# A change to a kernel

A Trainium2 kernel in raw Bass. Each change is traced through the code before it is run; then its result is given, and at the end why.

## The inputs

From the reference program:

~~~python
D_MODEL = 1024
BATCH = 1
SEQ = 128
DEPTH = 2
DEC_BATCH = 1
DEC_SEQ = 512
PAST_LEN = 128
GRID_W = 64
D_HYENA = 512
HYENA_ORDER = 2
HYENA_POS_BANDS = 16
HYENA_POS_DIM = 1 + 2 * HYENA_POS_BANDS
HYENA_FILTER_HIDDEN = 64
HYENA_WINDOW_SHIFT = 0.05
N_HEADS = 8
N_KV_HEADS = 2
HEAD_DIM = 64
ATT_Q = N_HEADS * HEAD_DIM
ATT_KV = N_KV_HEADS * HEAD_DIM
Q_BLOCK = 128
ROPE_THETA = 10000.0
D_SCONV = 512
N_BRANCH = 3
N_EXPERTS = 16
EXPERT_FF = 512
CAPACITY_FACTOR = 2
NORM_EPS = 1e-6
HY_COLS = (HYENA_ORDER + 1) * D_HYENA
ATT_COLS = ATT_Q + 2 * ATT_KV
SC_COLS = 3 * D_SCONV
GATE_COLS = N_BRANCH * D_MODEL
D_IN = HY_COLS + ATT_COLS + SC_COLS + GATE_COLS
F32 = jnp.float32
kernel_name = 'hybrid_diffusion_hyena_gqa_shortconv_ecmoe_step'
~~~

The reference program's inputs, by name, type and shape:

~~~text
x_prompt: float32 [1, 128, 1024]
x_sample: float32 [1, 512, 1024]
cache_k: float32 [1, 2, 128, 2, 64]
cache_v: float32 [1, 2, 128, 2, 64]
c: float32 [1, 1024]
c_ctx: float32 [1024]
mod_w: float32 [2, 1024, 6144]
mod_b: float32 [2, 6144]
norm1_w: float32 [2, 1024]
norm2_w: float32 [2, 1024]
w_in: float32 [2, 1024, 6912]
hy_short_w: float32 [2, 3, 1536]
hy_short_b: float32 [2, 1536]
hy_w1: float32 [2, 33, 64]
hy_b1: float32 [2, 64]
hy_w2: float32 [2, 64, 64]
hy_b2: float32 [2, 64]
hy_w3: float32 [2, 64, 2048]
hy_b3: float32 [2, 2048]
hy_decay: float32 [2, 2048]
hy_bias: float32 [2, 2, 512]
q_norm_w: float32 [2, 64]
k_norm_w: float32 [2, 64]
sc_w: float32 [2, 3, 512]
sc_b: float32 [2, 512]
w_br_a: float32 [2, 512, 1024]
w_br_b: float32 [2, 512, 1024]
w_br_c: float32 [2, 512, 1024]
w_o: float32 [2, 1024, 1024]
router_w: float32 [2, 1024, 16]
exp_w_gate: float32 [2, 16, 1024, 512]
exp_w_up: float32 [2, 16, 1024, 512]
exp_w_down: float32 [2, 16, 512, 1024]
~~~

## The kernel

This version passes the check below. Parts that the changes do not touch are left out, as marked.

~~~python
from contextlib import ExitStack
import concourse.bass as bass
import numpy as np
from concourse import mybir
ACT = mybir.ActivationFunctionType
ALU = mybir.AluOpType
AX = mybir.AxisListType
F32 = mybir.dt.float32
F32R = mybir.dt.float32r
U32 = mybir.dt.uint32
P = 128
D = 1024
KC = D // P
DEPTH = 2
LI, LS = 128, 512
T = LI + LS
NT = T // P
# ... lines 18 to 32 left out
SLOTS = CAP[0] + CAP[1]
# ... lines 34 to 36 left out
N_MOD, N_HY, N_SC, N_QKV, N_GATE, N_BR, N_WO, N_EXP = 24, 6, 6, 3, 12, 6, 4, 96
# ... lines 38 to 45 left out
MODS, LATE = DEPTH * N_MOD, 12
EARLY = MODS - LATE
STREAM = MODS + DEPTH * ITEMS
def place(l, p):
    return EARLY + l * ITEMS + p + (LATE if l or p >= P_BR else 0)
def mod_place(i):
    return i if i < EARLY else EARLY + P_BR + i - EARLY
V_MODB, V_N1, V_N2, V_HYW, V_HYB, V_SCW, V_SCB, NV = 0, 48, 56, 64, 100, 112, 124, 128
PHASES = 3
# ... lines 55 to 57 left out
    for g in range(STREAM):
        x = (g - MODS) % ITEMS - P_EXP if g >= MODS + P_BR else -1
        slot = x % LAP if x >= 0 and x % LAP >= SLOT else g % SLOT
        out.append((slot, counts[slot] + 1, last[slot]))
        counts[slot], last[slot] = counts[slot] + 1, g
    return out
HOMES = homes()
TWO_PI = (6.28125, 0.0019340515136718750, 2 * np.pi - 6.28125 - 0.0019340515136718750)
# ... lines 66 to 72 stand in the diff
        def sb(name, shape):
            return ctx.enter_context(nc.sbuf_tensor(name, shape, F32))
        def sem(name):
            return ctx.enter_context(nc.semaphore(name))
        ring = sb("ring", [P, SLOT, ITEM])
        X = sb("X", [P, KC, T])
# ... lines 79 to 84 stand in the diff
        cfi = sb("cfi", [P, 2, P])
        vec = sb("vec", [P, DEPTH, NV])
        fw = sb("fw", [P, 2 * P + 2])
        rw = sb("rw", [P, KC, NE])
        qkw = sb("qkw", [P, QK])
        cs = sb("cs", [P, KC, 32])
        cond = sb("cond", [P, KC, 2])
        mod = sb("mod", [P, DEPTH, 48, 2])
        ws = sb("ws", [P, DEPTH, 2, KC, 2])
        st5 = sb("st5", [P, NT, 10])
        rst5 = sb("rst5", [P, NT, 10])
        rs = sb("rs", [P, NT])
        mx = sb("mx", [P, 2])
        nb = sb("nb", [P, 2, 2])
        rsum = sb("rsum", [P, 2, 2])
        rinv = sb("rinv", [P, 2, 2])
        pst = sb("pst", [P, 3, 8])
        chosen = ctx.enter_context(nc.sbuf_tensor("chosen", [NE, SLOTS], U32))
        places = sb("places", [NE, SLOTS])
        idx = ctx.enter_context(nc.sbuf_tensor("idx", [SLOTS, NE], U32))
        last_places = sb("last_places", [SLOTS, 1])
        m8 = sb("m8", [NE, 8])
        eps = sb("eps", [P, 1])
        with nc.sbuf_tensor("front_r", [P, FRONT], F32R) as front_r:
            pass
        front = sb("front", [P, FRONT])
        with nc.sbuf_tensor("back_r", [P, BACK_R], F32R) as back_r:
            pass
        back = sb("back", [P, BACK])
        ps = ctx.enter_context(nc.psum_tensor("ps", [P, 8, 512], F32))
        def region(kb, shape, parts=P, r=False):
# ... lines 116 to 122 left out
            v = mem[0:parts, o:o + n]
# ... lines 124 to 149 left out
        sqt, sqs = region(126.25, [2, T]), region(131.5, [T])
# ... lines 151 to 174 left out
        W5 = [region_r(kb, [2, 512]) for kb in (56, 60, 64, 68, 41)]
        NQ5, UPQ = 5, 12
        hidT = (region_r(48, [2, 4, SLOTS]), region_r(51, [2, 4, SLOTS]))
        sg, hid = region(137, [DH], SLOTS), region(139, [DH], SLOTS)
        acc = [region(kb, [D]) for kb in (0, 4, 8, 12, 77)]
        hot = region(134, [T], SLOTS)
        landed = [sem(f"item_landed{s}") for s in range(LAP)]
        item_used = sem("item_used")
# ... lines 183 to 189 stand in the diff
        lay = sem("layer_vectors")
        s_cs, s_csz = sem("silu_cond"), sem("cs_zeroed")
        modrow_sb, modcol_ready, modcol_read = sem("modrow_sb"), sem("modcol_ready"), sem("modcol_read")
        f_stt, f_mm, f_arg, f_sin, f_win, f_winread = sem("f_windowed"), sem("f_mm"), sem("f_arg"), sem("f_sin"), sem("f_win"), sem("f_winread")
        f_ones, f_dec = sem("f_ones"), sem("f_dec")
        f_taps, f_tapsread = sem("f_taps"), sem("f_taps_read")
        k_ready, k_evac = sem("k_ready"), sem("k_evac")
        k_odd, k_first = sem("k_odd_copied"), sem("k_prompt_evac")
        k_stored = [sem(f"k_stored{i}") for i in range(2)]
        s_sq, s_added, s_ms, s_root, s_rt, s_spread, s_xn, s_h = (sem(n) for n in (
            "squares", "squares_added", "mean_square", "root", "rstd_ready", "rstd_spread", "x_normed", "h_ready"))
# ... lines 201 to 226 left out
        gathered = [sem(f"gathered{i}") for i in range(4)]
        numbers_in, hot_ready = sem("numbers_loaded"), sem("hot_ready")
        scattered, yo_free, acc_in, e_xt = sem("scattered"), sem("yo_free"), sem("acc_loaded"), sem("e_xt")
        e_x, e_up, e_silu, e_hid, e_t, e_hidT, e_yev, e_ycev = (sem(n) for n in (
            "e_x", "e_up", "e_silu", "e_hid", "e_t", "e_hidT", "e_yev", "e_ycev"))
        e_xhi, e_xlo = sem("e_x_hi"), sem("e_x_lo")
        e_hlo, e_whi, e_wlo, e_used = sem("e_hidT_lo"), sem("e_weights_hi"), sem("e_weights_lo"), sem("e_quarter_used")
        c_ready, c_read = sem("c_ready"), sem("c_read")
        out_st = sem("out_stored")
        block = ctx.enter_context(nc.Block())
        def apart(eng):
# ... lines 238 to 248 stand in the diff
        def step_mods(n):
            return (6 + n,) if n < 10 else (2 * n - 4, 2 * n - 3)
        def landing(g):
            return 16 * HOMES[g][1]
        def slot_of(g):
            return HOMES[g][0]
        def home(g):
# ... lines 256 to 261 stand in the diff
            return W2[:, u % 2, part, :].rearrange("p (k n) -> p k n", k=kc)
        def half_item(l, u):
            p = P_HY + u // 2
            at = place(l, p)
            w = home(at)
            if P_QKV <= p < P_GATE:
                return at, w[:, 1024 * (u % 2):1024 * (u % 2) + 1024]
# ... lines 269 to 276 left out
        def wait_half_used(eng, l, u):
            if u < UNITS1:
                eng.wait_ge(chunk_ready, l * CHUNKS + half_chunk(u))
            elif u < UNITS1 + 2 * N_BR:
                eng.wait_ge(mg_ready, l * MG + 2 * (u - UNITS1) + 2)
            else:
                eng.wait_ge(mg_ready, l * MG + 24 + u - UNITS1 - 2 * N_BR + 1)
# ... lines 284 to 300 left out
        def wait_spectrum(eng, n):
            if n % 5:
                eng.wait_ge(k_evac, n - n // 5)
            else:
                eng.wait_ge(k_first, n // 5 + 1)
        def wait_chunk_freed(eng, l, c):
            who, n = freed_by(c)
            if who == "act":
                eng.wait_ge(act_freed, l * A_FREED + n)
            else:
                eng.wait_ge(dve_freed, l * 8 + n)
# ... lines 312 to 320 left out
        def wait_chunk(eng, l, c):
            n = c + 1 if c < 24 else 24 + 4 * ((c - 24) // 3) + 2 + (c - 24) % 3
            eng.wait_ge(chunk_ready, l * CHUNKS + n)
        @block.sync
        def _(sp):
            def load(g):
                if HOMES[g][2] is not None:
                    sp.wait_ge(item_used, HOMES[g][2] + 1)
                sp.dma_start(home(g), a["stream"][g]).then_inc(landed[slot_of(g)], 16)
            for l in range(DEPTH):
                first = place(l, P_EXP)
                for g in range(place(l, 0) if l else 0, first):
                    load(g)
                for x in range(LAP):
                    if x == SLOT:
# ... lines 336 to 341 stand in the diff
                        sp.wait_ge(item_used, lap * LAP + (first + x - LAP + 1))
                        sp.dma_start(home(first + x), a["stream"][lap * LAP + (first + x)])\
                            .then_inc(landed[slot_of(first + x)], 16)
            for m in range(KC):
                sp.wait_ge(c_read, (DEPTH - 1) * 8 + m + 1)
                sp.dma_start(a["y"][:, m, :], X[:, m, :]).then_inc(out_st, 16)
            sp.wait_ge(out_st, 16 * KC)
        @block.gpsimd
        def _(pool):
            pool.dma_start(tneg[:], a["tneg"]).then_inc(tneg_in, 16)
# ... lines 352 to 358 stand in the diff
                pool.drain().then_inc(sg_free, 1)
            pool.drain().then_inc(yo_free, 1)
            for n in range(20):
                l, o, u = n // 10, n // 5 % 2, n % 5
                wait_spectrum(pool, n)
                apart(pool)
                kt, r = (u - 1) // 2, (u - 1) % 2
                dst = a["kspec"][l, o, 1 + 2 * kt:3 + 2 * kt, r] if u else a["kspec"][l, o, 0]
                pool.dma_start(dst.rearrange("i p n -> p i n"), kout[:, n % 2]).then_inc(k_stored[n % 2], 16)
# ... lines 368 to 374 stand in the diff
                        pool.wait_ge(sg_ready, l * 24 + g * 2 + (i + 5))
                        apart(pool)
                        pool.dma_start(a["gates"][g * 2 + i], sgb[:, i, :]).then_inc(sg_stored[i], 16)
                        pool.wait_ge(sg_stored[i], l * 192 + g * 16 + 16)
                        apart(pool)
                        pool.drain().then_inc(sg_free, 1)
                with pool.Fori(0, 7) as g:
                    store_gates(g)
                pool.wait_ge(prep_done, l + 1)
                apart(pool)
# ... lines 385 to 391 left out
                apart(pool)
# ... lines 393 to 396 left out
                apart(pool)
# ... lines 398 to 400 left out
                apart(pool)
# ... lines 402 to 405 left out
                apart(pool)
# ... lines 407 to 409 left out
                apart(pool)
                load_spectrum(1)
                end_phase(pool, l, 1)
                for n in range(24):
                    half, br, m = n // 12, n % 12 // 4, n % 4
                    if n >= 4:
                        pool.wait_ge(mg_read, l * MG + n - 3)
                        apart(pool)
                    pool.dma_start(sgin[:, n % 4, :], a["gates"][8 * br + 4 * half + m]).then_inc(sg_in[n % 4], 16)
                def gather(e):
                    pool.indirect_dma_start(xg[:, e % 4, :], None, a[f"rows{l}"],
                                            bass.IndirectOffsetOnAxis(ap=idx[:, e:e + 1], axis=0))\
                        .then_inc(gathered[e % 4], 16)
# ... lines 423 to 425 left out
                apart(pool)
                for e in range(3):
                    gather(e)
                for e in range(NE - 1):
# ... lines 430 to 433 left out
                    apart(pool)
                    pool.drain().then_inc(yo_free, 1)
                    pool.indirect_dma_start(a[f"acc{l}"], bass.IndirectOffsetOnAxis(ap=idx[:, e:e + 1], axis=0),
                                            yo[:, e % 2, :], None, compute_op=ALU.add).then_inc(scattered, 16)
                    if e + 3 < NE:
                        gather(e + 3)
                pool.drain().then_inc(yo_free, 1)
                end_phase(pool, l, 2)
        @block.tensor
        def _(pe):
# ... lines 444 to 450 left out
            def chunk(b, w, src, n, wait=None):
                for k, wp, hp, first, last in passes(n):
                    if wait and wp + hp == 0:
                        wait(k)
                    for c0, c1 in HALVES:
                        mm = pe.matmul(tokh(b)[:, c0:c1], w(wp)[:, k, :], src(hp, k)[:, c0:c1], start=first, stop=last)
                return mm
            def half_ready(l, u):
# ... lines 459 to 473 stand in the diff
                pe.drain().then_inc(e_used, 1)
            def mod_rows(i):
                w = item(mod_place(i)).rearrange("p (k n) -> p k n", k=KC)
                pe.wait_ge(modrow_sb, i)
                for k in range(KC):
                    j = k % 4
                    mm = pe.matmul(ps[32 * j:32 * j + 32, 6, 0:256], cs[:, k, :], w[:, k, :], start=k < 4, stop=k >= 4)
                mm.then_inc(item_used, 1)
            def mod_columns(i):
# ... lines 483 to 492 stand in the diff
                    pe.matmul(ps[:, 3, :], still[:, 0:P], still, start=True, stop=True)
            def modulation(i):
                mod_rows(i)
                if i:
                    mod_columns(i - 1)
            def network(n):
                apart(pe)
                w, src = ((fw[0:POS, 0:P], zfeat), (fw[:, P:2 * P], fh1))[n]
                for c0, c1 in HALVES:
                    mm = pe.matmul(tokh(0)[:, c0:c1], w, src[:, c0:c1], start=True, stop=True)
                mm.then_inc(f_mm, 1)
            def taps(n):
                l, o, t = n // 10, n // 5 % 2, n % 5
                if n:
                    pe.wait_ge(f_stt, n)
# ... lines 508 to 512 left out
            def spectrum(n):
# ... lines 514 to 518 left out
                if u == 0:
                    for r in range(2):
                        mm = pe.matmul(ps[:, b + r, :], cfi[:, r, :], (fa, fb)[r][:, unit % 2, 0, :],
# ... lines 522 to 547 left out
            for n in range(20):
# ... lines 549 to 552 left out
                if n == 5:
                    pe.wait_ge(consts, N_CONSTS)
                    pe.wait_ge(cft_in, 32)
                if n >= 5:
                    spectrum(n - 5)
                for i in step_mods(n)[1:]:
                    modulation(i)
            for n in range(15, 20):
# ... lines 561 to 569 stand in the diff
                    pe.wait_ge(conv_done, l * 12 + c + 1)
                    if c:
                        pe.wait_ge(tr_evac, l * 8 + c)
                    for t in range(NT):
                        x0 = LI + 1 + 256 * ((t - 1) % 2) + (t - 1) // 2
                        cols = slice(x0, x0 + 255, 2) if t else slice(0, P)
                        mm = pe.transpose(ps[:, 6 + t // 4, P * (t % 4):P * (t % 4) + P], cv[:, c % 2, cols], ident[:])
                    mm.then_inc(tr_ready, 1)
# ... lines 578 to 601 left out
                apart(pe)
# ... lines 603 to 613 left out
                apart(pe)
                for t in range(NT):
                    if t >= 2:
                        pe.wait_ge(a_trev, l * 6 + t - 1)
                    for j in range(4):
                        mm = pe.transpose(ps[:, 4 + t % 2, P * j:P * j + P], qkv[:, t, P * j:P * j + P], ident[:])
                    mm.then_inc(a_tr, 1)
                for t in range(NT):
                    mm = pe.transpose(tok(3)[:, P * t:P * t + P], qkv[:, t, NQ * HD:QK], ident[:])
# ... lines 623 to 627 left out
                apart(pe)
# ... lines 629 to 642 left out
                def turn_p(i):
                    for g in range(2):
# ... lines 645 to 647 left out
                        for kt in range(4):
                            mm = pe.transpose(ps[:, 4 + g, P * kt:P * kt + P], Pb[:, i % 2, g, P * kt:P * kt + P], ident[:])
# ... lines 650 to 652 left out
                    for g in range(2):
                        mm = pe.transpose(ps[:, 6, P * g:P * g + P], Pb[:, i % 2, g, P * 4:T], ident[:])
# ... lines 655 to 673 left out
                for g in range(2):
                    for j in range(4):
                        mm = pe.transpose(ps[:, 4 + g, P * j:P * j + P], Pp[:, g, P * j:P * j + P], ident[:])
# ... lines 677 to 693 left out
                for o in range(2):
# ... lines 695 to 722 left out
                    if l == 0 and o == 1:
                        pe.wait_ge(modcol_read, EARLY + LATE // 2)
                    forward(1)
                    if l == 0:
                        pe.wait_ge(y_odd, 2 * o + 2)
                        i0 = EARLY + LATE // 2 * o
# ... lines 729 to 734 left out
                    for r in range(2):
                        mm = pe.matmul(ps[:, 4 + r, :], csi[:, r, :], u_tm[:, 0, :], start=True, stop=True)
# ... lines 737 to 740 left out
                    if o == 0:
                        for r in range(2):
                            mm = pe.matmul(ps[:, 6, :], csi[:, r, :], Yp[:, r, :], start=r == 0, stop=r == 1)
                    else:
                        for m in range(4):
                            for r in range(2):
                                mm = pe.matmul(ps[:, 6, P * m:P * m + P], Yp[:, r, P * m:P * m + P], csi[:, r, :],
# ... lines 748 to 758 left out
                    chunk(n % 4, lambda part: w2(n // 2, 4, part)[:, :, P * (m % 2):P * (m % 2) + P],
                          lambda part, k: (Y_hi, Y_lo)[part][:, br, k, :], 4, wait).then_inc(mg_ready, 1)
                pe.wait_ge(mg_read, l * MG + 24)
                for c in range(KC):
                    half_ready(l, UNITS1 + 2 * N_BR + c)
                    if c >= 4:
                        pe.wait_ge(mg_read, l * MG + 24 + c - 3)
                    wait = (lambda k: pe.wait_ge(x_lo, l * OP + OP_M + k + 1)) if c == 0 else None
# ... lines 767 to 773 stand in the diff
                    for c0, c1 in HALVES:
                        mm = pe.matmul(tokh(0)[0:NE, c0:c1], rw[:, k, :], h[:, k, c0:c1], start=k == 0,
                                       stop=k == KC - 1)
                mm.then_inc(r_lg, 1)
                for n in range(2 * NT):
                    t, hf = n // 2, n % 2
                    if n == 2:
                        pe.wait_ge(r_lgT, l + 1)
                        apart(pe)
                        for i in range(NT):
                            mm = pe.transpose(ps[:, 6, NE * i:NE * i + NE], lgT[:, P * i:P * i + P], ident[0:NE, 0:NE])
                        mm.then_inc(r_lgt, 1)
                        pe.wait_ge(r_aff, l + 1)
                        for i in range(NT):
                            mm = pe.transpose(tok(1)[0:NE, P * i:P * i + P], aff[:, i, :], ident[:])
# ... lines 789 to 791 left out
                    for i in range(4):
                        mm = pe.transpose(ps[:, 4 + n % 2, P * i:P * i + P], h[:, 4 * hf + i, P * t:P * t + P],
                                          ident[:])
                    mm.then_inc(t_ready, 1)
                pe.wait_ge(r_places, l + 1)
                apart(pe)
                pe.transpose(ps[0:SLOTS, 0, 0:NE], places[:], ident[0:NE, 0:NE]).then_inc(r_placesT, 1)
                def turn_rows(ee, n):
                    pe.wait_ge(gathered[ee], n)
                    for k in range(KC):
                        bank, c0 = (5, SLOTS * k) if k < 6 else (4, SLOTS * (k - 2))
                        mm = pe.transpose(ps[:, bank, c0:c0 + SLOTS], xg[:, ee, P * k:P * k + P],
                                          ident[0:SLOTS, 0:SLOTS])
                    mm.then_inc(e_xt, 1)
                def experts(b, last):
                    for ee in range(4):
# ... lines 808 to 830 left out
                        def turn_hidden(hf):
                            pe.wait_ge(e_hid, l * 2 * NE + b * 8 + 2 * ee + hf + 1)
                            for i in range(2):
                                c0 = SLOTS * (2 * hf + i)
                                mm = pe.transpose(ps[:, 4, c0:c0 + SLOTS],
                                                  hid[:, P * (2 * hf + i):P * (2 * hf + i) + P],
                                                  ident[0:SLOTS, 0:SLOTS])
# ... lines 838 to 877 left out
                def turn_sum(m):
                    if m >= 4:
                        pe.wait_ge(c_read, l * 8 + m - 3)
                    for t in range(NT):
                        pe.matmul(tok(m % 4)[:, P * t:P * t + P], acc[t][:, P * m:P * m + P], ident[:], start=t <= 1, stop=False,
                                  is_transpose=True)
                def add_last(m):
                    for c0, c1 in ((0, LI), (LI, T)):
                        mm = pe.matmul(tok(m % 4)[:, c0:c1], yo[:, (NE - 1) % 2, P * m:P * m + P], hot[:, c0:c1],
# ... lines 887 to 899 left out
        def _(act):
            def copy(o, i):
                return act.activation(o, i, ACT.Copy)
            def split(l, u):
                at, src = half_item(l, u)
                wait_half_used(act, l, u - 2)
                act.wait_ge(landed[slot_of(at)], landing(at))
                copy(half_dst(u, 0), src).then_inc(w_hi, 1)
            def split_first(l, u):
                at, src = half_item(l, u)
                act.wait_ge(landed[slot_of(at)], landing(at))
                copy(half_dst(u, 0), src).then_inc(w_hi, 1)
            def square(i, c):
# ... lines 913 to 924 stand in the diff
                        x = dst[:, k, c0:c1] if n else h_x[:, k, c0:c1]
                        ins = act.activation(dst[:, k, c0:c1], x, ACT.Identity, bias=mod[:, l, 24 * n + k, g:g + 1])
                    ins.then_inc(s_h if n else x_hi, 1)
# ... lines 928 to 934 stand in the diff
            act.wait_ge(cond_in, 16)
            act.wait_ge(s_csz, 1)
            act.activation(cs[:, :, 0:2], cond[:], ACT.Silu).then_inc(s_cs, 1)
            for _ in range(SLOT):
                act.drain().then_inc(sg_ready, 1)
            act.drain().then_inc(e_ycev, 1)
            def mod_copy(i):
                act.wait_ge(item_used, mod_place(i) + 1)
                if i >= 4:
                    act.wait_ge(modcol_ready, i - 3 if i < EARLY else i - 1)
                copy(mod_row(i), ps[:, 6, 0:256]).then_inc(modrow_sb, 1)
            def window(n):
                l, o, t = n // 10, n // 5 % 2, n % 5
                if n >= 2:
                    act.wait_ge(f_stt, n - 1)
                act.activation(win[:, n % 2], dec[l][:, :, o, :], ACT.Exp, scale=tneg[:, t:t + 1]).then_inc(f_win, 1)
            def spectrum_odd(n):
# ... lines 952 to 957 left out
                else:
                    if n >= 2:
                        act.wait_ge(k_stored[n % 2], 16 * (n // 2))
# ... lines 961 to 973 left out
            act.wait_ge(tneg_in, 16)
            act.wait_ge(f_dec, 1)
            window(0)
            for n in range(20):
# ... lines 978 to 982 left out
                if n == 2:
                    act.wait_ge(x_in, 16)
                if 2 <= n < 2 + KC:
                    square(0, n - 2)
                if n >= 5:
                    spectrum_odd(n - 5)
                for i in step_mods(n)[1:]:
# ... lines 990 to 996 stand in the diff
                norm(l, 0, h_hi)
                act.wait_ge(pads, l + 1)
                def evac_tr(c):
                    act.wait_ge(tr_ready, l * 8 + c + 1)
                    dst = (u_tm, x1_tm)[c // 4][:, :, P * (c % 4):P * (c % 4) + P]
                    src = ps[:, 6:8, :].rearrange("p a n -> p (a n)")[:, 0:T].rearrange("p (t n) -> p t n", t=NT)
                    copy(dst, src).then_inc(tr_evac, 1)
                for c in range(24):
# ... lines 1005 to 1017 left out
                    split(l, c + 2)
                for n in range(9):
                    i, u = n // 3, n % 3
                    if u == 0:
                        split(l, 26 + 2 * i)
# ... lines 1023 to 1026 left out
                    if u == 2:
                        split(l, 27 + 2 * i)
                act.wait_ge(qs_ready, l + 1)
                act.activation(st5[:], st5[:], ACT.Sqrt, bias=eps[:, 0:1], scale=1.0 / HD).then_inc(qrt, 1)
# ... lines 1031 to 1049 left out
                copy(kT[:, 0:P], tok(3)[:, 0:LI])
                copy(kT[:, P + PAST:], tok(3)[:, LI:T]).then_inc(a_trev, 1)
                turn(2, True)
                def exp(i):
                    for g in range(2):
# ... lines 1055 to 1058 left out
                        act.activation(Pb[:, i % 2, g, :], src, ACT.Exp, bias=nb[:, i % 2, g:g + 1],
# ... lines 1060 to 1086 left out
                def late_add(i):
                    act.wait_ge(modcol_ready, i + 1)
                    for c in range(2):
                        n = 2 * (i % N_MOD) + c
                        ins = act.activation(mod[:, i // N_MOD, n, :], ps[:, 7, 2 * c:2 * c + 2], ACT.Identity,
                                             bias=vec[:, i // N_MOD, n:n + 1])
                    ins.then_inc(modcol_read, 1)
                for n in range(4):
# ... lines 1095 to 1099 left out
                    if l == 0 and kt:
                        i0 = EARLY + LATE // 2 * o
# ... lines 1102 to 1113 left out
                for br in range(3):
                    if br < 2:
                        split_first(l, UNITS1 + br)
                    for k in range(4):
                        copy(Y_hi[:, br, k, :], Y3[:, br, k, :]).then_inc(x_hi, 1)
                for u in range(UNITS1 + 2, UNITS):
                    split(l, u)
# ... lines 1121 to 1211 left out
        @block.vector
        def _(dve):
            settle = dve.drain
            def split(l, u):
                src = half_item(l, u)[1]
                dve.wait_ge(w_hi, l * UNITS + u + 1)
                dve.tensor_tensor(half_dst(u, 1), src, half_dst(u, 0).bitcast(F32), ALU.subtract).then_inc(w_lo, 1)
            def add_square(i, c):
# ... lines 1220 to 1225 stand in the diff
                    for g, c0, c1 in GROUPS:
                        ins = dve.scalar_tensor_tensor(out=h_lo[:, k, c0:c1], in0=h_x[:, k, c0:c1],
                                                       scalar=mod[:, l, k, g:g + 1],
# ... lines 1229 to 1241 stand in the diff
                        lo(k - 1)
                if n == 0:
                    lo(KC - 1)
            def residual(l, src, k, gate):
                for g, c0, c1 in GROUPS:
                    ins = dve.scalar_tensor_tensor(out=X[:, k, c0:c1], in0=src[:, c0:c1],
                                                   scalar=mod[:, l, gate + k, g:g + 1], in1=X[:, k, c0:c1],
                                                   op0=ALU.mult, op1=ALU.add)
                return ins
            dve.memset(still, 0.0).then_inc(still_zero, 1)
            dve.memset(cs[:], 0.0)
            dve.memset(eps[:], EPS)
            settle().then_inc(s_csz, 1)
            settle().then_inc(e_yev, 1)
# ... lines 1256 to 1263 stand in the diff
                dve.tensor_scalar(farg, tokh(0), fw[:, 2 * P + n:2 * P + n + 1], None, ALU.add)
                settle()
                dve.tensor_scalar(frnd, farg, float(1 / (2 * np.pi)), ROUND, ALU.mult, ALU.add)
                settle()
                dve.tensor_scalar(frnd, frnd, -ROUND, None, ALU.add)
                for part in TWO_PI:
                    settle()
                    dve.scalar_tensor_tensor(out=farg, in0=frnd, scalar=-part, in1=farg, op0=ALU.mult,
                                             op1=ALU.add)
                settle()
                dve.tensor_scalar(farg, farg, -PI_IN, PI_IN, ALU.max, ALU.min).then_inc(f_arg, 1)
            def taps(n):
# ... lines 1276 to 1282 left out
                for d in range(2):
                    ins = dve.scalar_tensor_tensor(out=fdir[:, d, :], in0=win[:, n % 2, d, :], scalar=SHIFT,
                                                   in1=ps[:, 4 + d, :], op0=ALU.add, op1=ALU.mult)
                ins.then_inc(f_stt, 1)
# ... lines 1287 to 1290 left out
                dve.tensor_tensor(fa[:, u, t, :], fdir[:, 0, :], fdir[:, 1, :], ALU.add)
                ins = dve.tensor_tensor(fb[:, u, t, :], fdir[:, 1, :], fdir[:, 0, :], ALU.subtract)
                if t <= 1:
                    settle()
                    ins = dve.tensor_tensor(fa[0:1, u, t, :], fa[0:1, u, t, :], fbias[:, l, o, :], ALU.add)
                ins.then_inc(f_tapsread, 1)
            def spectrum(n):
# ... lines 1298 to 1300 left out
                if n >= 2:
                    dve.wait_ge(k_stored[n % 2], 16 * (n // 2))
                even, odd = ps[:, 2 * (n % 2), :], kodd[:, n % 2, :]
                dve.tensor_tensor(kout[:, n % 2, 0, :], even, odd, ALU.add)
# ... lines 1305 to 1330 left out
                    dve.wait_ge(dec_in, 16)
                    magnitude(1)
                if n >= 5:
                    spectrum(n - 5)
                for i in step_mods(n)[1:]:
                    mod_add(i - 1)
            for n in range(15, 20):
# ... lines 1338 to 1343 stand in the diff
                                         in1=vec[:, l, V_N1 + 8 * n:V_N1 + 8 * n + 8].unsqueeze(2)
                                         .to_broadcast([P, KC, 2]),
# ... lines 1346 to 1360 stand in the diff
                    for tap in (0, 2):
                        settle()
                        ins = dve.scalar_tensor_tensor(out=dst, in0=src(tap), scalar=vec[:, l, w + tap:w + tap + 1],
                                                       in1=dst, op0=ALU.mult, op1=ALU.add)
                    return ins
                for c in range(24):
# ... lines 1367 to 1372 stand in the diff
                        if 2 <= c < 8 or c in (8, 9):
                            dve.wait_ge(tr_ready, l * 8 + c - 1)
                        ins = conv(cv[:, b, :], lambda i: raw[:, b, i:i + T + 1], V_HYW + 3 * c, V_HYB + c)
                        if c < 8:
                            ins.then_inc(conv_done, 1)
                        else:
                            settle()
# ... lines 1380 to 1388 left out
                    if (c - 12) % 6 < 4:
                        dve.wait_ge(act_freed, l * A_FREED + freed_by(12 + 6 * ((c - 12) // 6) + b)[1])
                        for c0, c1, x in pieces:
                            ins = dve.tensor_tensor(raw[:, b, 1 + c0 + x:1 + c1 + x], tokh(c % 3)[:, c0:c1],
                                                    ubuf[:, b, c0:c1], ALU.mult)
# ... lines 1394 to 1396 left out
                    else:
                        for c0, c1, x in pieces:
                            ins = dve.tensor_tensor(Y3[:, 2, j, c0:c1], tokh(c % 3)[:, c0:c1],
                                                    cv[:, b, c0 + x:c1 + x], ALU.mult)
# ... lines 1401 to 1403 left out
                for u in range(26, 32):
                    split(l, u)
                dve.wait_ge(act_freed, l * A_FREED + A_FREED)
                for t in range(NT):
# ... lines 1408 to 1410 left out
                    ins = dve.tensor_reduce(st5[:, t, :], prep[:, t % 2, :].rearrange("p (h d) -> p h d", h=10), AX.X,
                                            ALU.add)
                ins.then_inc(qs_ready, 1)
                def weigh(t):
                    qk = qkv[:, t, 0:QK]
                    heads = qk.rearrange("p (h d) -> p h d", h=10)
                    dve.tensor_tensor(heads, heads, rst5[:, t, :].unsqueeze(2).to_broadcast([P, 10, HD]), ALU.mult)
                    settle()
                    return dve.tensor_tensor(qk, qk, qkw[:], ALU.mult)
                def rotate(t):
                    v4 = "p (h a f i) -> p h a f i"
                    src = qkv[:, t, 0:QK]
                    dve.tensor_tensor(prep[:, t % 2, :].rearrange("p (h d) -> p h d", h=10),
                                      src.rearrange("p (h d) -> p h d", h=10),
                                      rope[:, 0, t - 1, :].unsqueeze(1).to_broadcast([P, 10, HD]), ALU.mult)
                    for f in range(2):
                        sin = rope[:, 1, t - 1, :].rearrange("p (a f i) -> p a f i", a=2, f=2)[:, :, f, :]
                        for axis in range(2):
                            dve.tensor_tensor(prep2[:, t % 2, :].rearrange(v4, h=10, a=2, f=2)[:, :, axis, f, :],
                                              src.rearrange(v4, h=10, a=2, f=2)[:, :, axis, 1 - f, :],
                                              sin[:, axis, :].unsqueeze(1).to_broadcast([P, 10, 16]), ALU.mult)
                    settle()
                    return dve.tensor_tensor(src, prep[:, t % 2, :], prep2[:, t % 2, :], ALU.add)
                for u in range(32, UNITS1):
                    split(l, u)
                    if u == 32:
                        dve.wait_ge(qrt, l + 1)
                        dve.wait_ge(lay, l * 32 + 32)
                        dve.reciprocal(rst5[:], st5[:])
# ... lines 1440 to 1442 left out
                    elif u == 33:
# ... lines 1444 to 1446 left out
                    elif u <= 37:
# ... lines 1448 to 1452 left out
                apart(dve)
                def row_max(i):
                    for g in range(2):
                        dve.wait_ge(a_s, l * 32 + 2 * i + g + 1)
                        src = ps[:, 2 * g:2 * g + 2, :].rearrange("p a n -> p (a n)")[:, 0:T]
                        dve.tensor_reduce(nb[:, i % 2, g:g + 1], src, AX.X, ALU.max, negate=True).then_inc(a_max, 1)
                def scale_rows(i):
                    for g in range(2):
                        dve.wait_ge(a_exp, l * 32 + 2 * i + g + 1)
                        dve.reciprocal(rinv[:, i % 2, g:g + 1], rsum[:, i % 2, g:g + 1])
# ... lines 1463 to 1468 left out
                dve.tensor_reduce(pst[:, 0, :], found, AX.X, ALU.max)
                settle()
                dve.tensor_tensor(rows, found, pst[:, 0, :].unsqueeze(2).to_broadcast([P, 8, P]),
# ... lines 1472 to 1474 left out
                dve.tensor_reduce(pst[:, 1, :], rows, AX.X, ALU.add)
                settle()
                dve.reciprocal(pst[:, 2, :], pst[:, 1, :])
                settle()
                dve.tensor_tensor(rows, rows, pst[:, 2, :].unsqueeze(2).to_broadcast([P, 8, P]),
# ... lines 1480 to 1485 left out
                for o in range(2):
                    dve.wait_ge(k_loaded, l * 64 + 32 * o + 32)
                    apart(dve)
                    for kt in range(2):
# ... lines 1490 to 1492 left out
                        dve.tensor_tensor(ysum[:, 0], even, yodd[kt], ALU.add)
                        dve.tensor_tensor(ysum[:, 1], even, yodd[kt], ALU.subtract).then_inc(y_sum, 1)
                        settle()
                        for i in range(2):
                            for j in range(2):
                                dve.tensor_tensor(ymul[:, 2 * i + j], ysum[:, i],
                                                  Kb[:, kt, i, j].unsqueeze(1).to_broadcast([P, 2, DH]), ALU.mult)
                        settle()
                        dve.tensor_tensor(ysum[:, 0, 0], ymul[:, 0, 0], ymul[:, 1, 1], ALU.add)
                        dve.tensor_tensor(ysum[:, 0, 1], ymul[:, 0, 1], ymul[:, 1, 0], ALU.subtract)
                        dve.tensor_tensor(ysum[:, 1, 0], ymul[:, 2, 0], ymul[:, 3, 1], ALU.subtract)
                        dve.tensor_tensor(ysum[:, 1, 1], ymul[:, 2, 1], ymul[:, 3, 0], ALU.add)
                        settle()
                        dve.tensor_tensor(Yb[:, kt, 0], ysum[:, 0], ysum[:, 1], ALU.add)
# ... lines 1507 to 1509 left out
                    for i in range(2):
                        dve.tensor_tensor(ymul[:, i], ps[:, 4:6, :], Kp[:, i].unsqueeze(1).to_broadcast([P, 2, DH]), ALU.mult)
                    settle()
                    dve.tensor_tensor(Yp[:, 0], ymul[:, 0, 0], ymul[:, 1, 1], ALU.add)
                    dve.tensor_tensor(Yp[:, 1], ymul[:, 0, 1], ymul[:, 1, 0], ALU.subtract).then_inc(y_mul, 1)
                    for n, m in enumerate((0, 1, None, 2, 3)):
# ... lines 1516 to 1519 left out
                        elif m is None:
# ... lines 1521 to 1535 left out
                for u in range(2):
                    split(l, UNITS1 + u)
                    branch_lo(u)
                for n in range(24):
# ... lines 1540 to 1545 left out
                    if br:
                        settle()
                        ins = dve.tensor_tensor(merged[:, c, :], merged[:, c, :], dst, ALU.add)
# ... lines 1549 to 1551 left out
                    if n % 2:
                        split(l, UNITS1 + 2 + n // 2)
# ... lines 1554 to 1558 left out
                for c in range(KC):
# ... lines 1560 to 1562 left out
                    if c + 2 < KC:
                        split(l, UNITS1 + 2 * N_BR + 2 + c)
# ... lines 1565 to 1572 left out
                dve.tensor_reduce(r1[:, :, 0:1], logits, AX.X, ALU.max)
                settle()
                dve.tensor_tensor(lg, logits, r1[:, :, 0:1].to_broadcast([P, NT, NE]), ALU.subtract)\
                    .then_inc(r_sub, 1)
                dve.wait_ge(r_exp, l + 1)
                dve.tensor_reduce(r1[:, :, 0:1], lg, AX.X, ALU.add)
                settle()
                dve.reciprocal(r1[:, :, 1:2], r1[:, :, 0:1])
                settle()
                dve.tensor_tensor(aff, lg, r1[:, :, 1:2].to_broadcast([P, NT, NE]), ALU.mult).then_inc(r_aff, 1)
                dve.wait_ge(r_affT, l + 1)
                dve.tensor_copy(work, tok(1)[0:NE, :])
                for g, c0, c1 in GROUPS:
                    for i in range(CAP[g] // 8):
                        o = 8 * i + (0 if g else CAP[1])
                        settle()
                        dve.max(m8[:], work[:, c0:c1])
                        settle()
                        dve.max_index(chosen[:, o:o + 8], m8[:], work[:, c0:c1])
                        dve.match_replace(work[:, c0:c1], m8[:], work[:, c0:c1], -1.0)
# ... lines 1593 to 1595 left out
                dve.tensor_scalar(places[:, 0:CAP[1]], places[:, 0:CAP[1]], float(LI), None, ALU.add).then_inc(r_places, 1)
# ... lines 1597 to 1656 left out
                for m in range(KC):
                    dve.wait_ge(c_ready, l * 8 + m + 1)
                    residual(l, tok(m % 4), m, 40).then_inc(c_read, 1)
# ... lines 1660 to 1664 left out
CONSTS = ("ident", "onesm", "sel", "zfeat", "tneg", "rope", "csi", "cfi", "cs", "cft", "numbers")
def constants():
    f = np.float32
    out = {"ident": np.eye(P), "onesm": np.full((P, P), 1 / D)}
    sel = np.zeros((P, 2))
    for g in range(2):
        sel[g::32, g] = 1
    out["sel"] = sel
    z, tn = np.zeros((POS, T)), np.zeros((P, NT))
    halves = np.concatenate([np.arange(0, LS, 2), np.arange(1, LS, 2)])
    for (g, c0, c1), L in zip(GROUPS, (LI, LS)):
# ... lines 1676 to 1678 left out
        z[:, c0:c1] = np.concatenate([(n / (L - 1))[:, None], np.cos(ang), np.sin(ang)], 1).T
        for t in range(c0 // P, c1 // P):
            tn[:, t] = -n[P * t - c0:P * t - c0 + P] / (L - 1)
# ... lines 1682 to 1688 left out
    out["rope"] = np.stack([x.reshape(4, P, HD).transpose(1, 0, 2) for x in (cosv, sinv)], 1)
# ... lines 1690 to 1694 left out
    out["csi"], out["cfi"] = ci.transpose(1, 0, 2), fi.transpose(1, 0, 2)
# ... lines 1696 to 1736 left out
def kernel(**inputs):
# ... lines 1738 to 1749 left out
    arrays["vec"] = np.concatenate(
# ... lines 1751 to 1783 left out
~~~

## The check

Each version is built for the chip and then run in the instruction-level simulator with its race detector on. The run must end, and the outputs must be finite and agree with the reference within bounds. A version can fail by a data race, a semaphore race, a deadlock, NaN or inf, wrong values, a read of memory that it has not written, or a refusal by the build. The simulator fills memory that was never written with NaN and refuses most reads of bytes that still belong to an earlier tile. The race detector takes semaphore waits and drains, with what follows from them, as order. Queue order serves between TensorE's matmuls and transposes, except in the row-tile case below; on another engine it does not order a compute instruction's write after an earlier compute instruction's read, whatever the distance. It also counts as data races, when nothing orders them, two engines on one PSUM bank and 32-partition quadrant, reads included; two matmuls from different row tiles of one tiling mode into one bank and quadrant; and two Pool instructions in which different Q7 cores both read or both write the same 16 partitions, the cores being counted from each operand's start partition. A wait on an engine's compute instruction covers its earlier compute instructions. Most reads of SBUF or PSUM bytes last written under another tensor's name are refused, padding included.

## Change 1, to the kernel above

~~~diff
--- before.py
+++ after.py
@@ -66,7 +66,7 @@
 ROUND = 1.5 * 2.0 ** 23
 PI_IN = 3.1415925
 SEQ_C = LI
-N_CONSTS = 16 * 5
+N_CONSTS = 16 * 4
 QSCALE = HD ** -0.5
 def build(nc, a):
     with ExitStack() as ctx:
@@ -79,6 +79,7 @@
         ident = sb("ident", [P, P])
         onesm = sb("onesm", [P, P])
         sel = sb("sel", [P, 2])
+        colsum = sb("colsum", [P, 2, 2])
         tneg = sb("tneg", [P, NT])
         rope = sb("rope", [P, 2, NT - 1, HD])
         csi = sb("csi", [P, 2, P])
@@ -183,7 +184,7 @@
         phase = sem("phase")
         still_zero = sem("zeros_to_multiply")
         cond_in, sel_in, x_in, consts = sem("cond_in"), sem("sel_in"), sem("x_in"), sem("consts")
-        tneg_in = sem("tneg_in")
+        tneg_in, ident_in = sem("tneg_in"), sem("ident_in")
         waited = sem("waited")
         lay_net, lay_vec, filt_in = sem("network_loaded"), sem("vectors_loaded"), sem("filter_loaded")
         dec_in, cft_in = sem("second_decay_loaded"), sem("filter_tables_loaded")
@@ -238,11 +239,7 @@
             eng.sem_inc(waited, 1)
         def end_phase(eng, l, n):
             eng.drain().then_inc(phase, 1)
-            eng.wait_ge(phase, l * (4 * PHASES) + 4 * (n + 2))
-            apart(eng)
-        def end_prologue(eng):
-            eng.drain().then_inc(phase, 1)
-            eng.wait_ge(phase, 4)
+            eng.wait_ge(phase, l * (4 * PHASES) + 4 * (n + 1))
             apart(eng)
         def mod_row(i):
             return mrow[:, i % 4, :] if i < EARLY else late_row[:, i % 2, :]
@@ -256,6 +253,10 @@
             return ring[:, HOMES[g][0], :] if HOMES[g][0] < SLOT else extra[HOMES[g][0] - SLOT]
         def tok(b):
             return ps[:, 2 * b:2 * b + 2, :].rearrange("p a n -> p (a n)")[:, 384:1024]
+        def ms_bank(l, n):
+            return ps[:, 0 if l or n else 6, :]
+        def spread_at(l, n):
+            return tok(1 if l or n else 2)
         def tokh(b):
             return ps[:, 2 * b:2 * b + 2, :].rearrange("p a n -> p (a n)")[:, 192:832]
         def w2(u, kc, part):
@@ -336,6 +337,8 @@
                         sp.wait_ge(t_evac, (l + 1) * 2 * NT)
                         sp.wait_ge(rows_out, (l + 1) * 16 * NT)
                         sp.wait_ge(r_sub, l + 1)
+                    if x == 6:
+                        sp.wait_ge(gathered[0], l * 64 + 16)
                     load(first + x)
                 with sp.Fori(1, N_EXP // LAP) as lap:
                     for x in range(LAP):
@@ -352,7 +355,8 @@
             pool.wait_ge(filt_in, 48)
             apart(pool)
             pool.dma_start(X[:], a["x"]).then_inc(x_in, 16)
-            pairs = [(cfi, "cfi"), (ident, "ident"), (onesm, "onesm"), (rope, "rope"), (csi, "csi")]
+            pool.dma_start(sel[:], a["sel"]).then_inc(sel_in, 16)
+            pairs = [(cfi, "cfi"), (onesm, "onesm"), (rope, "rope"), (csi, "csi")]
             for dst, name in pairs:
                 pool.dma_start(dst[:], a[name]).then_inc(consts, 16)
             for i in range(2):
@@ -368,7 +372,6 @@
             for i in range(2):
                 pool.wait_ge(k_stored[i], 160)
                 apart(pool)
-            end_prologue(pool)
             for l in range(DEPTH):
                 def store_gates(g):
                     for i in range(2):
@@ -459,15 +462,16 @@
                 pe.wait_ge(w_lo, l * UNITS + u + 1)
                 if u % 2:
                     pe.sem_inc(item_used, 1)
-            def row_norm(l, n):
+            def mean_squares(l, n):
                 pe.wait_ge(s_added, 7 * (2 * l + n + 1))
                 for t in range(NT):
-                    mm = pe.matmul(ps[:, 0, t:t + 1], sqs[:, P * t:P * t + P], onesm[:, 0:1], start=True, stop=True)
+                    mm = pe.matmul(ms_bank(l, n)[:, t:t + 1], sqs[:, P * t:P * t + P], onesm[:, 0:1], start=True, stop=True)
                 mm.then_inc(s_ms, 1)
+            def spread(l, n):
                 pe.wait_ge(s_rt, 2 * l + n + 1)
                 apart(pe)
                 for t in range(NT):
-                    mm = pe.matmul(tok(1)[:, P * t:P * t + P], rs[:, t:t + 1].to_broadcast([P, P]), ident[:],
+                    mm = pe.matmul(spread_at(l, n)[:, P * t:P * t + P], rs[:, t:t + 1].to_broadcast([P, P]), ident[:],
                                    start=True, stop=True)
                 mm.then_inc(s_spread, 1)
             for _ in range(NQ5):
@@ -483,10 +487,15 @@
                 pe.wait_ge(modrow_sb, i + 1)
                 pe.wait_ge(modcol_read, i)
                 if i == 0:
+                    pe.wait_ge(ident_in, 16)
+                if i == EARLY:
                     pe.wait_ge(sel_in, 16)
                 for c in range(2):
-                    mm = pe.matmul(ps[:, 7, 2 * c:2 * c + 2], mod_row(i)[:, P * c:P * c + P], sel[:],
-                                   start=True, stop=True)
+                    if i < EARLY:
+                        mm = pe.transpose(ps[:, 7, P * c:P * c + P], mod_row(i)[:, P * c:P * c + P], ident[:])
+                    else:
+                        mm = pe.matmul(ps[:, 7, 2 * c:2 * c + 2], mod_row(i)[:, P * c:P * c + P], sel[:],
+                                       start=True, stop=True)
                 mm.then_inc(modcol_ready, 1)
             def warm(n):
                 for _ in range(n):
@@ -561,9 +570,14 @@
                 spectrum(n)
                 if n == 15:
                     mod_columns(EARLY - 1)
-            end_prologue(pe)
+                elif n == 16:
+                    mean_squares(0, 0)
+                elif n == 18:
+                    spread(0, 0)
             for l in range(DEPTH):
-                row_norm(l, 0)
+                if l:
+                    mean_squares(l, 0)
+                    spread(l, 0)
                 def h_part(part, k):
                     return (h_hi, h_lo)[part][:, k, :]
                 def transposes(c):
@@ -767,7 +781,8 @@
                     chunk(c % 4, lambda part: w2(c, KC, part),
                           lambda part, k: m_lo[:, k, :] if part else m_hi[k // 4][:, k % 4, :], KC, wait)\
                         .then_inc(mg_ready, 1)
-                row_norm(l, 1)
+                mean_squares(l, 1)
+                spread(l, 1)
                 pe.wait_ge(lay, l * 32 + 32)
                 for k in range(KC):
                     pe.wait_ge(s_h, l * 8 + k + 1)
@@ -913,12 +928,15 @@
                 if c >= 3:
                     act.wait_ge(s_added, 7 * i + c - 2)
                 act.activation(sqt[:, c % 2, :] if c else sqs, X[:, c, :], ACT.Square).then_inc(s_sq, 1)
+            def root(l, n):
+                act.wait_ge(s_ms, l * 2 + n + 1)
+                act.activation(rs[:], ms_bank(l, n)[:, 0:NT], ACT.Sqrt, bias=eps[:, 0:1]).then_inc(s_root, 1)
             def norm(l, n, dst):
-                if n == 0:
+                if l or n:
+                    root(l, n)
+                if l and n == 0:
                     split_first(l, 0)
                     split_first(l, 1)
-                act.wait_ge(s_ms, l * 2 + n + 1)
-                act.activation(rs[:], ps[:, 0, 0:NT], ACT.Sqrt, bias=eps[:, 0:1]).then_inc(s_root, 1)
                 for k in range(KC):
                     act.wait_ge(s_xn, l * 16 + 8 * n + k + 1)
                     for g, c0, c1 in GROUPS:
@@ -928,7 +946,7 @@
             act.dma_start(cond[:], a["cond"]).then_inc(cond_in, 16)
             for dst, src in ((fw[:], a["fw"]), (zfeat, a["zfeat"])):
                 act.dma_start(dst, src).then_inc(lay_net, 16)
-            act.dma_start(sel[:], a["sel"]).then_inc(sel_in, 16)
+            act.dma_start(ident[:], a["ident"]).then_inc(ident_in, 16)
             act.dma_start(vec[:], a["vec"]).then_inc(lay_vec, 16)
             for dst, src in ((fbias, a["fbias"]), (w3, a["w3"]), (dec[0], a["decay"][0])):
                 act.dma_start(dst, src).then_inc(filt_in, 16)
@@ -990,7 +1008,13 @@
                     mod_copy(i)
             for n in range(15, 20):
                 spectrum_odd(n)
-            end_prologue(act)
+                if n == 15:
+                    act.wait_ge(f_stt, 20)
+                    split_first(0, 0)
+                elif n == 16:
+                    root(0, 0)
+                elif n == 17:
+                    split_first(0, 1)
             for l in range(DEPTH):
                 for dst, src in ((rw[:], a["router"][l]), (qkw[:], a["qkw"][l])):
                     act.dma_start(dst, src).then_inc(lay, 16)
@@ -1220,6 +1244,9 @@
                 dve.wait_ge(s_sq, 8 * i + c + 1)
                 settle()
                 dve.tensor_tensor(sqs, sqs, sqt[:, c % 2, :], ALU.add).then_inc(s_added, 1)
+            def reciprocal_root(l, n):
+                dve.wait_ge(s_root, l * 2 + n + 1)
+                dve.reciprocal(rs[:], rs[:]).then_inc(s_rt, 1)
             def norm(l, n, dst):
                 def lo(k):
                     dve.wait_ge(x_hi, l * OP + k + 1)
@@ -1229,13 +1256,16 @@
                                                        in1=h_hi[:, k, c0:c1].bitcast(F32),
                                                        op0=ALU.add, op1=ALU.subtract)
                     ins.then_inc(x_lo, 1)
-                dve.wait_ge(s_root, l * 2 + n + 1)
-                dve.reciprocal(rs[:], rs[:]).then_inc(s_rt, 1)
+                if l or n:
+                    reciprocal_root(l, n)
+                if l and n == 0:
+                    split(l, 0)
+                    split(l, 1)
                 dve.wait_ge(s_spread, l * 2 + n + 1)
                 for k in range(KC):
                     for g, c0, c1 in GROUPS:
                         ins = dve.scalar_tensor_tensor(out=dst[:, k, c0:c1], in0=X[:, k, c0:c1],
-                                                       scalar=ws[:, l, n, k, g:g + 1], in1=tok(1)[:, c0:c1],
+                                                       scalar=ws[:, l, n, k, g:g + 1], in1=spread_at(l, n)[:, c0:c1],
                                                        op0=ALU.mult, op1=ALU.mult)
                     ins.then_inc(s_xn, 1)
                     if n == 0 and k:
@@ -1256,8 +1286,10 @@
             def mod_add(i):
                 l, n = i // N_MOD, 2 * (i % N_MOD)
                 dve.wait_ge(modcol_ready, i + 1)
-                dve.tensor_tensor(mod[:, l, n:n + 2, :], ps[:, 7, 0:4].rearrange("p (c g) -> p c g", c=2),
-                                  vec[:, l, n:n + 2].unsqueeze(2).to_broadcast([P, 2, 2]),
+                parts = ps[:, 7, 0:256].rearrange("p (c j x) -> p c x j", c=2, j=4)[:, :, 0:2, :]
+                dve.tensor_reduce(colsum[:], parts, AX.X, ALU.add)
+                settle()
+                dve.tensor_tensor(mod[:, l, n:n + 2, :], colsum[:], vec[:, l, n:n + 2].unsqueeze(2).to_broadcast([P, 2, 2]),
                                   ALU.add).then_inc(modcol_read, 1)
             def argument(n):
                 dve.wait_ge(f_mm, n + 1)
@@ -1338,6 +1370,11 @@
                 spectrum(n)
                 if n == 15:
                     mod_add(EARLY - 1)
+                    split(0, 0)
+                elif n == 16:
+                    reciprocal_root(0, 0)
+                elif n == 17:
+                    split(0, 1)
             settle()
             def weighed_scale(l, n):
                 dve.scalar_tensor_tensor(out=ws[:, l, n], in0=mod[:, l, 24 * n + 8:24 * n + 16, :], scalar=1.0,
@@ -1346,15 +1383,13 @@
                                          op0=ALU.add, op1=ALU.mult)
             for l, n in ((0, 0), (0, 1), (1, 0)):
                 weighed_scale(l, n)
-            end_prologue(dve)
+            settle()
             for l in range(DEPTH):
                 dve.wait_ge(consts, N_CONSTS)
                 for b in range(2):
                     for c0 in (0, LI + 1, T + 2):
                         ins = dve.memset(raw[:, b, c0:c0 + 1], 0.0)
                 ins.then_inc(pads, 1)
-                split(l, 0)
-                split(l, 1)
                 norm(l, 0, h_x)
                 def conv(dst, src, w, bias):
                     dve.tensor_scalar(dst, src(1), vec[:, l, w + 1:w + 2], vec[:, l, bias:bias + 1], ALU.mult, ALU.add)
@@ -1367,6 +1402,9 @@
                     b = c % 2
                     settle()
                     split(l, c + 2)
+                    if l == 0 and c == 12:
+                        for i in range(2):
+                            dve.wait_ge(k_stored[i], 160)
                     if c < 12:
                         before = (c // 2) * 2 + c % 2
                         dve.wait_ge(act_freed, l * A_FREED + before + 1)
~~~

### Trace

1. The hunks, in order.
- `N_CONSTS` goes from 80 to 64.
- New SBUF `colsum [P,2,2]`, 16 bytes per partition. New semaphore `ident_in`.
- `end_phase` waits for `4*(n+1)` instead of `4*(n+2)`, and `end_prologue` is removed from pool, pe, act and dve.
- `ms_bank` (bank 6 for the first norm, else 0) and `spread_at` (tok(2), else tok(1)) are new.
- sync: at x == 6 it waits `gathered[0] >= l*64+16`.
- pool: `sel` is loaded on the pool queue and `ident` on the act queue.
- pe: `row_norm` is split into `mean_squares` and `spread`. `mod_columns` becomes transposes for i < EARLY. The first norm moves into spectrum trips 16 and 18.
- act: `root` is split out; `split_first(0,0)`, `root(0,0)` and `split_first(0,1)` go into trips 15 to 17.
- dve: `reciprocal_root` is split out; `mod_add` reduces four partial rows; splits move; a `k_stored` wait is added at c == 12.

2. Constants count. `pairs` now has cfi, onesm, rope, csi: 4 × 16 = 64 = `N_CONSTS`. `ident` has its own semaphore, and `sel` keeps `sel_in`. PE waits `consts` at n == 5, so onesm is in before `mean_squares(0,0)` at n == 16. The count closes.

3. Who reads `ident`? `mod_columns(0)` waits `ident_in >= 16`, and later PE uses follow in PE program order. Both the transpose and `spread` use it on PE only. `mod_columns(EARLY)` waits `sel_in`; i == EARLY is reached in the late set, and the late rows use `sel` through `pe.matmul`. Both tables are waited for.

4. Phase count. Four engines increment (pool, pe, act, dve), as `4 * PHASES` says. Before, the prologue gave 4, so phase n of layer l ended at 4 + 12l + 4(n+1). Without it, 12l + 4(n+1): l=0 n=0 gives 4, l=1 n=2 gives 24 in all. Each engine drains once per phase, so the counts agree.

5. PSUM for `mod_columns`, i < EARLY. `pe.transpose(ps[:, 7, P*c:P*c+P], mod_row(i)[:, ...], ident[:])` writes 256 fp32 columns, 1 KiB of bank 7. The `warm` filler matmul writes bank 3. Bank 7 was already held for columns under `modcol_read` and `modcol_ready`. `pe.wait_ge(modcol_read, i)` comes before each write. In the late path, act's `late_add` still reads `ps[:, 7, 2*c:2*c+2]`, which is what the matmul form writes.

6. Values. `mod_rows` puts k%4 = j into partitions 32j..32j+31, from `cs[:, k, :]` with 32 columns. `cs` is zeroed except columns 0:2, so rows 32j+g carry group g's partial sum. `sel[g::32, g] = 1` sums exactly these rows. After transposing, column 32j+g of block c holds partial j. `"p (c j x) -> p c x j", c=2, j=4` has x of 32 values, `[:, :, 0:2, :]` takes g = 0,1, and AX.X sums j. That gives [P,2,2] = (c, g), matching `mod[:, l, n:n+2, :]`. Equal to the matmul sum. Finite input: are all 128 rows of `mod_row` written? `mod_copy` copies `ps[:, 6, 0:256]` whole, and the four row tiles cover 128 partitions. All finite.

7. `colsum` hazards. `tensor_reduce` writes it, `settle()` drains, and the add reads it. The next `mod_add` writes `colsum` again after the previous add read it, on the same engine: a write after an earlier read, which queue order does not cover. Is there a drain or a wait between? The next `mod_add(i+1)` begins with `dve.wait_ge(modcol_ready, i+2)`. PE's increment for it follows `pe.wait_ge(modcol_read, i+1)`, which is incremented by exactly that add. So the wait implies the add finished. Ordered. The reduce's read of bank 7 also precedes the add through the drain, so `modcol_read` covers it.

8. Does the prologue barrier's removal free memory too soon? First, `mean_squares(0,0)` at n == 16 writes `ps[:, 6, 0:5]`. Bank 6 holds the rows of `mod_rows`, read by act's `mod_copy`. The last early row is i = EARLY-1 = 35, and `mod_columns(35)` at n == 15 waits `modrow_sb >= 36`, so the copy of bank 6 is done. `step_mods(19)` gives 34 and 35, so rows end inside n < 20. The later reader of bank 6 is `root(0,0)`, under `s_ms`.

9. `spread(0,0)` at n == 18 writes tok(2): banks 4 and 5, columns 384:1024 of the pair, so 384..511 of bank 4 and all of bank 5. Who uses banks 4 and 5 in the prologue? dve's `taps` reads `ps[:, 4 + d, :]` up to n = 19, and `spectrum` uses banks `b + r` with even at `2*(n%2)`, so banks 0 to 3. The last taps is read by the `scalar_tensor_tensor` with `.then_inc(f_stt, 1)`. Is that before PE's spread? `spread` waits `s_rt >= 1`, incremented by `reciprocal_root(0,0)` at dve's n == 16 in the second loop, after all 20 taps on dve. A wait on an engine's compute instruction covers its earlier compute instructions, so those reads are done.

10. tok(2) against the following layer: `spread_at(0,0)` is read in dve `norm`, while PE goes on to the first chunks. PE chunk 0 waits `x_lo` per k. Chunks write `tokh(b)`, b = c % 3; chunk 2 writes banks 4 and 5. By chunk 2, chunk 0 has consumed every `x_lo` up to k = 7. `lo(k)` follows the s_xn reads on dve, and `lo(KC-1)` comes after the k = 7 read, so tok(2) is free. Chunk 0 writes tokh(0), banks 0 and 1, which spectra 18 (even, b=0) and 19 (banks 2, 3) used. Their readers are dve's `spectrum(n)` and act's `spectrum_odd(n)`. Chunk 0 waits w_lo/x_lo: x_lo from dve's `norm` comes after spectrum(19) on dve, and x_hi from act's `norm` comes after `spectrum_odd(19)`. But `x_hi` waits are perhaps only through x_lo: `lo` waits `x_hi`, which act increments after its spectrum_odd. Covered transitively, if the first matmul waits for k = 0. The pass order's wait is `wait and wp + hp == 0`, and the chunk 0 wait itself is left out.

11. The first matmul into banks 0 and 1 is a pass with wp = hp = 0, so it needs at least h_hi[0], by an act increment in `norm`, after `spectrum_odd(19)`. Dve's spectrum(19) precedes s_xn, on which act waits before h. Ordered both ways.

12. SBUF aliasing. The removed barrier also separated the filter buffers (win, fa, fb, kout, kodd) from phase-0 buffers (W2, h_x, h_hi). Offsets in the region lists are mostly left out; what shows are the waits placed for them. `split_first(0,0)` on act writes `half_dst(0,0)`, guarded by `act.wait_ge(f_stt, 20)`, meaning W2 slot 0 lies over buffers dead after the last windowing. Act's `split_first(0,1)` is at n == 17, after `spectrum_odd(17)`. dve's `split(0,0)` at n == 15 waits `w_hi >= 1`.

13. Does W2 overlie fa/fb, which PE still reads until spectrum 19? Unit changes every five n, so 15..19 read unit 3%2 = 1. `split(0,1)` after spectrum 17 hints at nothing certain. The offsets are not shown, so no claim.

14. kout, k_stored. `dve.wait_ge(k_stored[i], 160)` at l == 0, c == 12 guards a Y3 overlap with kout: each store slot has 10 stores × 16 = 160, matching. Pool still waits 160 on its own before layer 0. Act writes over kout would have to follow the c >= 12 dve work. Act's `norm` writes h_hi after `s_xn`.

15. Deadlock test. Sequence: PE n=16 `mean_squares` waits `s_added >= 7`, from squares with `square(0, n-2)` at act n = 2..9. Then `s_ms`; act `root` at n = 16 after spectrum_odd(16); dve reciprocal at n = 16 after spectrum(16); PE spectrum(17) needs nothing from them beyond evacuation of 15; PE n = 18 `spread` waits `s_rt >= 1`, needing dve trip 16. dve's `split(0,0)` at n = 15 needs act n = 15, which needs f_stt 20, met by dve's earlier loop. act's split_first needs `landed` of half item 0: place(0, P_HY) = EARLY + 0 in the ring, whose load waits `item_used`, incremented by the prologue rows. With the last early row at n = 19 of the main loop and act n = 15 after it, the load is free to come. No cycle.

16. sync at x == 6: `gathered[0] >= l*64+16`. Gathers use `gathered[e % 4]`, 16 experts, four per semaphore, so 64 per layer; the first gather(0) makes l*64+16. Gather 0 is issued before the expert loop, after idx; it needs no weights at x >= 6. If the first x items 0..5 suffice up to there, no cycle: pool's gather 0 waits on the router path, and PE there uses merge weights loaded earlier. Could gather(4), also on `gathered[0]`, blur the wait? gather(4) is issued after e = 1's scatter, which needs expert 0's gather finished, so 16 comes only from gather 0.

17. dve's neighbours. `reciprocal(rs, rs)` then `norm` reads tok(2) under s_spread. `settle()` then `ws` from `weighed_scale`, then a new `settle()` before `norm` reads `ws`: this replaces the barrier's drain. `rs` is written by root after `s_ms`, and root's next write of it, `root(0,1)`, waits on s_ms, PE work after the spread read. Act's Identity reads `mod[:, l, k, g]` written by dve: ordered by s_xn, after all mod_add.

18. PE hazard: fp32 transposes with `ident` beside first-flag clearing. Transposing block c = 1 into bank 7 clears bits only, and nothing accumulates there. `mean_squares` in bank 6 is five start=True column writes, data kept. `mod_rows` afterwards restarts with start=k<4.

19. Late `mod_rows` writes bank 6 again in layer 0, long after `root(0,0)` read it: PE passed `s_rt` in spread, which follows `s_root`. PE tr into banks 6/7 also follows. dve's last read of bank 7 (mod_add(35)) precedes dve's `reciprocal_root`, so `s_rt` orders it too.

20. Space: 16 bytes for `colsum`, 32-byte at most; the total cannot be formed from the shown lines. Semaphores gain one, and the total is partly hidden.

21. Weighing. No printed line yields a fault. The riskiest access is `spread(0,0)` into banks 4 and 5 while the prologue still runs; `pe.wait_ge(s_rt, ...)` behind dve's trip 16 closes it. The remaining risk is the hidden region overlaps formerly covered by the barrier, for which explicit waits (`f_stt` 20, `k_stored` 160) have been placed. A pass is forecast.

Verdict before the run: it passes the check (chance of passing: 70 in 100).

### Result

The version passed the check. It also gave the right result on a Trainium2 chip.

## Why change 1 passed

A near version failed with a data race:

~~~text
RaceCondition: Single-core race (core 0)
READ(ws) without proper synchronization with prior op WRITE(ws) which is DVE instruction #232, but this READ is only synchronized with DVE instructions through #231.
Prior Instruction I-17136 : DVE TensorScalarPtr out=[dt.float32@ws_set:[[64, 128], [1, 16]]] in=[dt.float32@mod_set+16:[[192, 128], [1, 16]], 1, dt.float32@vec_set+48:[[256, 128], [1, 8], [0, 2]]] op0=AluOpType.add reverse0=False op1=AluOpType.mult reverse1=False apply_transpose=False is_tensor_scalar_addr=False is_scalar_tensor_tensor=True is_tensor_tensor_scan=False negate_second_output=False 
[cut]
~~~

From that version to this one:

~~~diff
--- before.py
+++ after.py
@@ -1384,4 +1384,5 @@
             for l, n in ((0, 0), (0, 1), (1, 0)):
                 weighed_scale(l, n)
+            settle()
             for l in range(DEPTH):
                 dve.wait_ge(consts, N_CONSTS)
~~~

The tightest spot is `ws` on the Vector engine. Three `weighed_scale` calls write `ws[:, l, n]`, and `norm(0, 0, h_x)` soon reads `ws[:, l, n, k, g:g + 1]` as a scalar. Before the change, `end_prologue(dve)` stood between them, and its `eng.drain()` ordered the pair. The change removes that call, moves the two `split` calls that preceded `norm` into the prologue for layer 0, and puts `settle()` (`dve.drain`) in its place.

The near version lacks only that `settle()`. Its message names the pair: a read of `ws` against DVE #232, a write of `ws` taking `vec_set+48`, which is `V_N1` = 48, so layer 0, n = 0. The read was synchronized only through #231, so the waits in between, such as the one on `s_spread`, did not cover that write: `s_rt` was incremented earlier, in trip 16.

The rule comes from the message and from the Trainium skill's Vector engine page: the automatic flush after an op does not make a same-engine read-after-write safe.

The prologue's printed cross-engine orders rest on several waits, among them `s_rt`, `s_added`, `f_stt` and `w_hi`; parts of the buffer overlap are not printed.

The trace in hindsight. The forecast was right. Step 17 decided it: the new `settle()` "replaces the barrier's drain".

Step 6 is false where it says "the four row tiles": the outputs start at PSUM partitions 32j and each matmul contracts over all 128 partitions, so they are column tiles; the coverage of 128 partitions still holds. Step 15 is unsupported where it says "landed of half item 0: place(0, P_HY) = EARLY + 0": the value of `P_HY` is not printed, so that index is a guess. Step 8's "i = EARLY-1 = 35" recounts: 48 - 12 = 36, less 1. Step 21 ranked `spread(0,0)` riskiest, whereas the near version broke at `ws`.

Steps 12 to 14 rested on left-out offsets, step 10 partly on a left-out wait, and step 20 on totals not shown. The pass settles those doubts for the simulator; the chip run gave the right result.

To carry over. When a barrier holding a drain is removed, check each same-engine write before it that a later instruction of that engine reads, and find the drain or covering wait that now orders the pair.
